# A change to a kernel

A Trainium2 kernel in Tile for eight cores. Each change is traced through the code before it is run; then its result is given, and at the end why.

## The inputs

From the reference program:

~~~python
D_MODEL = 1024
BATCH = 1
SEQ = 1024
DEPTH = 1
HEAD_DIM = 64
N_Q_HEADS = 8
N_KV_HEADS = 2
Q_PER_KV = N_Q_HEADS // N_KV_HEADS
ATTN_WIDTH = N_Q_HEADS * HEAD_DIM
KV_WIDTH = N_KV_HEADS * HEAD_DIM
WINDOW = 128
ATTN_BLOCK = WINDOW
CONV_WIDTH = D_MODEL // 2
CONV_KERNEL = 31
MIX_WIDTH = ATTN_WIDTH + CONV_WIDTH
IN_WIDTH = ATTN_WIDTH + 2 * KV_WIDTH + 2 * CONV_WIDTH
N_EXPERTS = 32
TOP_K = 4
D_EXPERT = D_MODEL
SWIGLU_LIMIT = 7.0
SWIGLU_ALPHA = 1.702
EXPERT_BLOCK = 128
RMS_EPS = 1e-5
LN_EPS = 1e-5
kernel_name = "hymba_conformer_swa_sink_moe"
_drawn_inputs = setup_float32
def setup_float32(seed: int = 0) -> dict:
    key = jax.random.key(0)
    ks = jax.random.split(key, 24)
    f32 = jnp.float32
    def nrm(k, shape, scale):
        return jax.random.normal(k, shape, f32) * scale
    L = DEPTH
    return {
        "x": nrm(ks[0], (BATCH, SEQ, D_MODEL), 1.0),
        "g_mix": 1.0 + nrm(ks[1], (L, D_MODEL), 0.02),
        "w_in": nrm(ks[2], (L, D_MODEL, IN_WIDTH), D_MODEL ** -0.5),
        "b_in": nrm(ks[3], (L, IN_WIDTH), 0.02),
        "sinks": nrm(ks[4], (L, N_Q_HEADS), 0.5),
        "w_dw": nrm(ks[5], (L, CONV_KERNEL, CONV_WIDTH), CONV_KERNEL ** -0.5),
        "b_dw": nrm(ks[6], (L, CONV_WIDTH), 0.02),
        "ln_g": 1.0 + nrm(ks[7], (L, CONV_WIDTH), 0.02),
        "ln_b": nrm(ks[8], (L, CONV_WIDTH), 0.02),
        "g_attn_out": 1.0 + nrm(ks[9], (L, ATTN_WIDTH), 0.02),
        "g_conv_out": 1.0 + nrm(ks[10], (L, CONV_WIDTH), 0.02),
        "w_out": nrm(ks[11], (L, MIX_WIDTH, D_MODEL), MIX_WIDTH ** -0.5),
        "b_out": nrm(ks[12], (L, D_MODEL), 0.02),
        "g_ffn": 1.0 + nrm(ks[13], (L, D_MODEL), 0.02),
        "w_router": nrm(ks[14], (L, D_MODEL, N_EXPERTS), D_MODEL ** -0.5),
        "b_router": nrm(ks[15], (L, N_EXPERTS), 0.01),
        "w1": nrm(ks[16], (L, N_EXPERTS, D_MODEL, 2 * D_EXPERT), D_MODEL ** -0.5),
        "b1": nrm(ks[17], (L, N_EXPERTS, 2 * D_EXPERT), 0.02),
        "w2": nrm(ks[18], (L, N_EXPERTS, D_EXPERT, D_MODEL), D_EXPERT ** -0.5),
        "b2": nrm(ks[19], (L, N_EXPERTS, D_MODEL), 0.02),
        "g_final": 1.0 + nrm(ks[20], (D_MODEL,), 0.02),
    }
def setup_float32(seed=0):
    import zlib
    import numpy as np
    out = dict(_drawn_inputs(seed))
    spreads = {}
    factors = {'sinks': 4.76, 'b_router': 2.713, 'b1': 6.849, 'b2': 7.955, 'g_final': 2.95}
    for name, (base, spread) in spreads.items():
        noise = np.random.default_rng([zlib.crc32(name.encode()), seed]).standard_normal(out[name].shape)
        drawn = base * np.exp(spread * noise) if base else spread * noise
        out[name] = __import__('jax').numpy.asarray(drawn.astype(out[name].dtype))
    for name, factor in factors.items():
        out[name] = (out[name] * factor).astype(out[name].dtype)
    return out
def setup_inputs():
    return {k: jnp.asarray(v).astype(jnp.bfloat16) for k, v in setup_float32(0).items()}
~~~

## The kernel

This version passes the check below. Parts that the changes do not touch are left out, as marked.

~~~python
import numpy as np
import ml_dtypes
from concourse import bass, mybir
from concourse.libnrt import ArmIdentity
from concourse.kernels.custom_comms.operand import get_peer_info
dt = mybir.dt
bf, f32, f16, i32, u32 = dt.bfloat16, dt.float32, dt.float16, dt.int32, dt.uint32
AF = mybir.ActivationFunctionType
ALU = mybir.AluOpType
AX = mybir.AxisListType
SH = ("core_a", "core_b", "hbm")
GROUPS = [list(range(8))]
CAP = 256
# ... lines 14 to 17 left out
        other = ArmIdentity(k, n=128)
# ... lines 19 to 27 left out
def kernel(tc, ins, outs):
    nc = tc.nc
    V, S, T, P = nc.vector, nc.scalar, nc.tensor, nc.gpsimd
    PSUM, DRAM = bass.MemoryType.PSUM, bass.MemoryType.DRAM
# ... lines 32 to 49 left out
    with ExitStack() as stk:
        keep = stk.enter_context(tc.tile_pool(name="keep", bufs=1))
        dpool = stk.enter_context(tc.tile_pool(name="dram", bufs=1, space=DRAM))
        wpool = stk.enter_context(tc.tile_pool(name="wp", bufs=1))
        h_all = dpool.tile([1024, 1024], bf, name="h_all")
        part = [dpool.tile([1280, 512], bf, name=f"part{i}") for i in range(2)]
        identf = keep.tile([128, 136], f32, name="identf")
        mhalf = keep.tile([128, 1], f32, name="mhalf")
        ident = keep.tile([128, 128], bf, name="ident")
        x_mid = keep.tile([128, 1024], f32, name="x_mid")
        gfinB = keep.tile([128, 1024], bf, name="gfinB")
        b1T = keep.tile([128, 2, 32], f32, name="b1T")
        b2s = keep.tile([32, 1024], bf, name="b2s")
        GT = keep.tile([32, 128], f16, name="GT")
        cnt_i = keep.tile([128, 4], i32, name="cnt_i")
        gidx = keep.tile([128, 8], u32, name="gidx")
        sidx = keep.tile([128, 8], u32, name="sidx")
        gate = keep.tile([128, 8], f32, name="gate")
        yr = [keep.tile([128, 1024], bf, name=f"yr{i}") for i in range(2)]
        sw = [keep.tile([128, 3, 2, 256], bf, name=f"sw{i}") for i in range(2)]
        SLOT = 8192
# ... lines 71 to 73 left out
        def here(shape, dtp, name):
            n = int(np.prod(shape[1:])) * mybir.dt.size(dtp)
            t = wpool.tile(shape, dtp, name=name, offset=BASE + cursor[0])
            cursor[0] += (n + 31) // 32 * 32
            return t
        def there(shape, dtp, name, off):
            return wpool.tile(shape, dtp, name=name, offset=BASE + off)
        w_in = wpool.tile([128, 8, 1792], bf, name="w_in", offset=6 * SLOT)
        diag = wpool.tile([128, 4, 31, 64], f16, name="diag", offset=10 * SLOT)
        w_out = wpool.tile([128, 8, 1024], bf, name="w_out", offset=12 * SLOT)
        xh = here([128, 1024], bf, "xh")
        xo = here([128, 1024], bf, "xo")
# ... lines 86 to 99 left out
        mixT = here([128, 8, 128], f16, "mixT")
        cnT = here([128, 4, 128], f16, "cnT")
        assert cursor[0] <= 32768
        cursor[0] = 32768
        zz = here([128, 4, 128], f32, "zz")
        tz = here([128, 4, 128], f32, "tz")
        zn = here([128, 512], f16, "zn")
        rows = here([1, 4864], bf, "rows")
# ... lines 108 to 114 stand in the diff
        b1r = here([32, 256], bf, "b1r")
        tid = here([128, 8], f32, "tid")
        ones_bf = here([128, 128], f16, "ones_bf")
        zt = here([128, 512], bf, "zt")
        perm = here([128, 128], f16, "perm")
        vT = here([128, 46], f32, "vT")
        wdT = here([128, 4, 32], f16, "wdT")
        gffnB = here([128, 1024], bf, "gffnB")
        wrf = here([128, 8, 32], f32, "wrf")
        hb = here([128, 2, 512], bf, "hb")
# ... lines 125 to 127 left out
        Vt = here([128, 8, 4, 3], f16, "Vt")
        ohss = [here([128, 256], f16, f"ohs{i}") for i in range(16)]
        smalls = here([128, 384], f32, "smalls")
        scur = [0]
        def small(n):
            a = scur[0]
            scur[0] += n
            assert scur[0] <= 384
            return smalls[:, a:a + n]
        xmg = there([128, 1024], f32, "xmg", 16384)
        xmT = there([128, 8, 128], f32, "xmT", 20480)
        def rstd_v(v, ssq, n, eps, pre=1.0):
            V.tensor_scalar(v, ssq, pre / n, eps, op0=ALU.mult, op1=ALU.add)
        def rstd_p(r, v):
            return P.tensor_tensor(r, v, mhalf[:], op=ALU.pow)
        def after(d, other, why):
            tc.add_manual_dep(d.ins, other.ins.name,
                              mybir.DependencyInfo(mybir.DependencyClass.Sync, mybir.DependencyReason.DATA), reason=why)
        wchunks = []
        prev = []
        gatekeeper = []
        def stream(out, in_):
            d = nc.sync.dma_start(out=out, in_=in_)
            if len(prev) >= 3:
                after(d, prev[-3], "keep the DMA queue short")
            if gatekeeper:
                after(d, gatekeeper[0], "let the routing exchange go first")
            prev.append(d)
        def load_chunk():
            i = len(wchunks)
            e, c = divmod(i, 6)
            slot = i if i < 19 else i - 19
            t = wpool.tile([128, 8, 512], bf, name=f"wc{i}", offset=slot * SLOT if slot < 14 else EXTRA + (slot - 14) * SLOT)
            if c < 4:
                src = ins["w1"][0, e].rearrange("(k p) f -> p k f", p=128)[:, :, c * 512:(c + 1) * 512]
            else:
                src = ins["w2"][0, e].rearrange("(k p) f -> p k f", p=128)[:, :, (c - 4) * 512:(c - 3) * 512]
            for h in range(2):
                stream(t[:, 4 * h:4 * h + 4, :], src[:, 4 * h:4 * h + 4, :])
            wchunks.append(t)
        with ExitStack() as sa:
            psA = sa.enter_context(tc.tile_pool(name="psA", bufs=1, space=PSUM))
            def tr(shape, dtp, name):
                return psA.tile(shape, dtp, name=name, tag="tr", bufs=2)
            def bank(shape, name, tag):
                return psA.tile(shape, f32, name=name, tag=tag)
            nc.sync.dma_start(out=xo[:], in_=ins["x"][0, bass.ds(pid * 128, 128), :])
            nc.sync.dma_start(out=xh[:], in_=ins["x"][0, bass.ds(((pid + 7) % 8) * 128, 128), :])
            offs = {}
            o = 0
            rowsrc = []
            for nme, src in (("b_v", ins["b_in"][0:1, 640:768]), ("sinks", ins["sinks"][0:1, :]),
                             ("b_dw", ins["b_dw"][0:1, :]),
                             ("b_out", ins["b_out"][0:1, :]), ("g_ffn", ins["g_ffn"][0:1, :]),
                             ("b_router", ins["b_router"][0:1, :]), ("g_final", ins["g_final"][:].unsqueeze(0))):
                n = src.shape[1]
                offs[nme] = (o, o + n)
                rowsrc.append((rows[0:1, o:o + n], src))
# ... lines 186 to 192 stand in the diff
                stream(w_in[:, :, a:b], w_in_r[:, :, a:b])
                if q >= 3:
                    dst, src = late.pop(0)
                    nc.sync.dma_start(out=dst, in_=src)
            for hf in range(4):
# ... lines 198 to 213 stand in the diff
            P.dma_start(out=rowsrc[2][0], in_=rowsrc[2][1])
            def row(nme, a=0, b=None):
                s, e = offs[nme]
                return rows[0:1, s + a:(s + b if b is not None else e)]
            sched = tc.manual_schedule(engines=COMPUTE)
            sa.enter_context(sched)
            lg = small(36)
            V.memset(mhalf[:], -0.5)
            V.memset(ones_bf[:], 1.0)
            V.memset(zt[:], 0.0)
            for t in sw:
                V.memset(t[:], 0.0)
            V.memset(lg, -3e38)
# ... lines 227 to 234 stand in the diff
            V.tensor_copy(ident[:], id16)
            V.tensor_copy(perm[:, 0:64], cbs[:, 64:128])
# ... lines 237 to 248 stand in the diff
            pows = []
            for i, xt in ((0, xo), (1, xh)):
                rstd_v(xv[:, i:i + 1], xssq[:, i:i + 1], 1024, 1e-5)
                pows.append(rstd_p(xr[:, i:i + 1], xv[:, i:i + 1]))
# ... lines 253 to 258 stand in the diff
                tpa = psA.tile([128, 8, 128], f16, name="tpa", tag=("c0", "c1")[i])
                for k in range(8):
                    T.transpose((tpd if k < 5 else tpa)[:, k, :], us[i][:, k * 128:(k + 1) * 128], id16)
                ts = slice(128, 256) if i == 0 else slice(0, 128)
                for k in range(5, 8):
                    S.activation(uTa[:, k - 5, ts], tpa[:, k, :], AF.Copy, scale=vT[:, k:k + 1])
                V.tensor_tensor(uTd[:, :, ts], tpd[:, 0:5, :], vT[:, 0:5].unsqueeze(2).to_broadcast([128, 5, 128]), op=ALU.mult)
            def make_diag(eng, c):
                eng.tensor_tensor(diag[:, c], id64.unsqueeze(1).to_broadcast([128, 31, 64]),
                                  wdT[:, c, 0:31].unsqueeze(2).to_broadcast([128, 31, 64]), op=ALU.mult)
            with tc.issue_after(pows[1].ins):
                make_diag(P, 2)
# ... lines 271 to 277 stand in the diff
                pv = bank([128, 128], "pv", tag)
                T.matmul(pv[:], lhsT=ones_bf[0:1, :], rhs=row("b_v"), start=True, stop=False)
                for k in range(8):
                    T.matmul(pv[:], lhsT=uT(k, ti * 128, ti * 128 + 128), rhs=w_in[:, k, 640:768], start=False, stop=k == 7)
                S.copy(vS[:, ti, :], pv[:])
            def q_proj(j, tag):
                pq = bank([128, 128], "pq", tag)
                for k in range(8):
                    T.matmul(pq[:], lhsT=w_in[:, k, j * 128:(j + 1) * 128], rhs=uT(k, 128, 256), start=k == 0, stop=k == 7)
                S.activation(qT[:, j, :], pq[:], AF.Identity, bias=qb[:, j:j + 1], scale=0.125)
            psk = tr([128, 512], f32, "psk")
            T.matmul(psk[:, 0:8], lhsT=ones_bf[0:1, :], rhs=row("sinks"), start=True, stop=True)
            S.copy(skB.rearrange("p (g b a) -> p g a b", g=2, b=2), psk[:, 0:8].rearrange("p (g a b) -> p g a b", g=2, a=2))
            v_proj(1, "c0")
            pk = bank([128, 256], "pk", "m0")
            for k in range(8):
                T.matmul(pk[:], lhsT=w_in[:, k, 512:640], rhs=uT(k), start=k == 0, stop=k == 7)
            S.activation(kT[:], pk[:], AF.Identity, bias=vT[:, 12:13])
            q_proj(0, "c1")
            q_proj(1, "m1")
            pks = bank([128, 256], "pks", "m0")
            T.matmul(pks[:], lhsT=perm[:], rhs=kT[:], start=True, stop=True)
            S.copy(kTs[:], pks[:])
            den, negm, es, mx, denh = small(8), small(8), small(8), small(8), small(8)
            def att_scores(g):
                sc = bank([128, 4, 256], "sc", "sc")
# ... lines 304 to 316 left out
                for j in range(4):
                    S.activation(prs[g][:, j, :], sc[:, j, :], AF.Exp, bias=negm[:, 4 * g + j:4 * g + j + 1],
                                 accum_out=den[:, 4 * g + j:4 * g + j + 1])
# ... lines 320 to 331 left out
            def conv_in(c, tags):
# ... lines 333 to 336 left out
                T.matmul(pg[:], lhsT=ones_bf[0:1, :], rhs=mask[0:1, 272:430], start=True, stop=False)
# ... lines 338 to 340 left out
                V.tensor_scalar(aa[:], pa[:], vT[:, 14 + c:15 + c], None, op0=ALU.add)
                S.activation(th[:], pg[:], AF.Tanh, bias=bgh[:, c:c + 1], scale=0.5)
                V.scalar_tensor_tensor(uc[:, c, :], th[:], 1.0, aa[:], op0=ALU.add, op1=ALU.mult)
            cvs = []
            def conv_taps(c):
                if c == 0:
                    for h in range(2):
                        cvs.append(bank([128, 4, 64], f"cv{h}", f"c{h}"))
                        T.matmul(cvs[h][:], lhsT=ones_bf[0:1, :],
                                 rhs=row("b_dw").rearrange("o (c h d) -> o c h d", c=4, h=2)[:, :, h, :], start=True, stop=False)
                for t in range(31):
                    for h in range(2):
                        hs = slice(64 * h, 64 * h + 64)
                        T.matmul(cvs[h][:, c, :], lhsT=uc[hs, c, t:t + 128], rhs=diag[hs, c, t, :],
                                 start=False, stop=(t == 30 and c == 3))
            flip = [0]
            def bcast(nme, a, b):
                p = bank([128, 512], "bc", f"m{flip[0] % 2}")
                flip[0] += 1
# ... lines 360 to 371 stand in the diff
            att_tr(1)
            av = bank([128, 512], "av", "sc")
            att_out(av, 0)
            conv_taps(0)
            S.activation(es, es, AF.Exp)
            att_out(av, 1)
            V.tensor_tensor(den, den, es, op=ALU.add)
            V.reciprocal(denh.rearrange("p (g a b) -> p g a b", g=2, a=2), den.rearrange("p (g b a) -> p g a b", g=2, b=2))
            V.tensor_tensor(an[:].rearrange("p (h d) -> p h d", h=8), av[:].rearrange("p (h d) -> p h d", h=8),
                            denh.unsqueeze(2).to_broadcast([128, 8, 64]), op=ALU.mult)
            conv_taps(1)
            bssq, bv, br_ = small(2), small(2), small(2)
            S.activation(sq[:, 0:512], an[:], AF.Square, accum_out=bssq[:, 0:1])
            tpb = tr([128, 8, 128], f16, "tpb")
            for k in range(4):
# ... lines 387 to 399 stand in the diff
                for k in range(4):
                    T.matmul(PAf[:, hf * 512:(hf + 1) * 512], lhsT=mixT[:, k, :],
                             rhs=w_out[:, k, hf * 512:(hf + 1) * 512], start=k == 0, stop=k == 3)
            for hf in range(2):
                S.copy(gffnB[:, hf * 512:(hf + 1) * 512], bcast("g_ffn", hf * 512, hf * 512 + 512))
            for hf in range(2):
# ... lines 406 to 411 stand in the diff
                V.bn_stats(st[:, 6 * h:6 * h + 6], cvs[h][:].rearrange("p a b -> p (a b)"))
            V.bn_aggr(mv, st.rearrange("p (a b) -> p a b", a=2))
            rstd_v(lv, mv[:, 1:2], 1.0, 1e-5)
            rstd_p(rl, lv)
            S.copy(brB, bcast("b_router", 0, 32))
            b1ps = tr([128, 1024], bf, "b1ps")
            for g in range(2):
                T.transpose(b1ps[:, g * 32:(g + 1) * 32], b1r[:, g::2], ident[0:32, 0:32])
            V.tensor_scalar(b1T[:, 0, :], b1ps[:, 0:32], 0.0, None, op0=ALU.add)
            V.tensor_scalar(b1T[:, 1, :], b1ps[:, 32:64], 1.0, None, op0=ALU.add)
            znv = zn[:].rearrange("p (c h d) -> p c h d", c=4, h=2)
# ... lines 423 to 428 stand in the diff
                    T.transpose(zts[i][:, c, :], zn[:, c * 128:(c + 1) * 128], id16)
            for c in range(4):
# ... lines 431 to 451 stand in the diff
            V.tensor_scalar(rc, br_[:, 1:2], 0.5, None, op0=ALU.mult)
            tfs = []
            for hf in range(2):
                sl = slice(hf * 512, (hf + 1) * 512)
                V.scalar_tensor_tensor(x_mid[:, sl], pos[hf][:], rc, xb[:, sl], op0=ALU.mult, op1=ALU.add)
                tf = tr([128, 4, 128], f32, "tf")
# ... lines 458 to 475 stand in the diff
            V.max(m8, lg[:, 0:32])
            V.tensor_scalar(nm0, m8[:, 0:1], -1.0, None, op0=ALU.mult)
            S.activation(g4, m8[:, 0:4], AF.Exp, bias=nm0, accum_out=gs_)
            S.activation(e32, lg[:, 0:32], AF.Exp, bias=nm0)
            V.memset(m8[:, 4:8], -3e38)
            V.match_replace(lgr, m8, lg, 3e38)
# ... lines 482 to 487 stand in the diff
                hv = h_all[:, :].rearrange("t (a d) -> a t d", a=2)
                incs = []
                incs.append(cc.remote_dma_broadcast_einops(hv[0], hb[:, 0, :], remote_sem=cc.sems[0], repeat="R p f -> S (R p) f"))
                incs.append(cc.remote_dma_broadcast_einops(Gr[:], G[:], remote_sem=cc.sems[1], rearrange="R p (S j) -> S p R j"))
                incs.append(cc.remote_dma_broadcast_einops(hv[1], hb[:, 1, :], remote_sem=cc.sems[2], repeat="R p f -> S (R p) f"))
                cc.wait_inc(cc.sems[1], incs[1], acquire=[Gr[:]])
# ... lines 494 to 511 stand in the diff
                         rhs=mb[:, r:r + 1, :].to_broadcast([128, 8 - r, 4]), start=False, stop=r == 7)
            V.tensor_scalar(Vt[:, :, :, 1], Gr[:], 1.0, None, op0=ALU.mult)
# ... lines 514 to 541 stand in the diff
                load_chunk()
            sm.enter_context(tc.manual_schedule(engines=COMPUTE))
            def shapes(eng, hi):
                out = []
                for e in range(4):
                    n = eng.value_load(cnt_i[0:1, e:e + 1], min_val=1, max_val=hi)
                    reg = eng.shape_register(e)
                    eng.move_shape([reg], [((1, n),)])
                    out.append(reg)
                return out
            def gather(e):
                for m in range(2):
                    P.indirect_dma_start(out=xg[(e % 2) * 2 + m][:], out_offset=None, in_=h_all[:, :],
                                         in_offset=bass.IndirectOffsetOnAxis(ap=gidx[:, e * 2 + m:e * 2 + m + 1], axis=0))
            def transposes(e):
                for m in range(2):
                    g = xg[(e % 2) * 2 + m]
                    tp = psM.tile([128, 8, 128], bf, name="tpm", tag="tpm", bufs=2)
                    for k in range(8):
                        T.transpose(tp[:, k, :], g[:, k * 128:(k + 1) * 128], ident[:])
                    (V.tensor_copy if m == 0 else S.copy)(xTs[e % 2][:, :, m * 128:(m + 1) * 128], tp[:])
            pending = []
            def drain():
                while pending:
                    pending.pop(0)()
            def mm1(e, p):
                ac, xT = act[e % 2], xTs[e % 2]
                w = wchunks[e * 6 + p]
                ph = [psM.tile([128, 2, 256], f32, name=f"ph{g}", tag=f"ph{g}", bufs=2) for g in range(2)]
                for i in range(2):
                    for g in range(2):
                        for k in range(8):
                            c0 = i * 256 + g
                            T.matmul(ph[g][:, i, :].shape_from_register(shT[e]), lhsT=w[:, k, c0:c0 + 255:2],
                                     rhs=xT[:, k, :].shape_from_register(shT[e]), start=k == 0, stop=k == 7)
                a, b, c = (sw[p % 2][:, q] for q in range(3))
                for i in range(2):
                    bc = e * 8 + 2 * p + i
                    V.tensor_scalar(a[:, i, :].shape_from_register(shV[e]), ph[0][:, i, :].shape_from_register(shV[e]),
                                    b1T[:, 0, bc:bc + 1], 7.0, op0=ALU.add, op1=ALU.min)
                    S.activation(b[:, i, :].shape_from_register(shS[e]), ph[1][:, i, :].shape_from_register(shS[e]), AF.Identity,
                                 bias=b1T[:, 1, bc:bc + 1])
                    S.activation(c[:, i, :].shape_from_register(shS[e]), a[:, i, :].shape_from_register(shS[e]), AF.Sigmoid, scale=1.702)
                drain()
                def rest():
                    V.tensor_scalar(b, b, 8.0, -6.0, op0=ALU.min, op1=ALU.max)
# ... lines 588 to 626 stand in the diff
            transposes(0)
# ... lines 628 to 633 stand in the diff
                    drain()
# ... lines 635 to 646 stand in the diff
            ob = wpool.tile([128, 4, 256], bf, name="ob", offset=10 * SLOT + 4096)
            sqf = wpool.tile([128, 512], bf, name="sqf", offset=11 * SLOT)
# ... lines 649 to 668 stand in the diff
                        V.tensor_scalar(ob[:, q, :], x2[:, q * 256:q * 256 + 256], rf, None, op0=ALU.mult)
                    else:
                        S.activation(ob[:, q, :], x2[:, q * 256:q * 256 + 256], AF.Copy, scale=rf)
                for arm in tc.SwitchCoreId([ET.Pool, ET.SP], n=128):
# ... lines 673 to 684 left out
~~~

## The check

Each version is built for the chip and then run in the instruction-level simulator with its race detector on. The run must end, and the outputs must be finite and agree with the reference within bounds. A version can fail by a data race, a semaphore race, a deadlock, NaN or inf, wrong values, a read of memory that it has not written, or a refusal by the build. The simulator fills memory that was never written with NaN and refuses most reads of bytes that still belong to an earlier tile. Tile gives a tile its slot at its first write; tiles of one tag take their slots in the order in which the code first writes them, while other ready work may be reordered; a deadlock over slots is found when the kernel is built.

## Change 1, to the kernel above

~~~diff
--- before.py
+++ after.py
@@ -108,7 +108,8 @@
         sq = here([128, 1024], bf, "sq")
         cbs = here([128, 576], f16, "cbs")
         id16, upper, iota, id64 = cbs[:, 0:128], cbs[:, 128:256], cbs[:, 256:512], cbs[:, 512:576]
-        vr = here([46, 128], bf, "vr")
+        vr = here([22, 128], bf, "vr")
+        vr2 = here([24, 128], bf, "vr2")
         wd = here([31, 512], bf, "wd")
         mask = here([128, 430], bf, "mask")
         wr = here([128, 8, 32], bf, "wr")
@@ -186,7 +187,8 @@
                 o += n
             w_in_r = ins["w_in"][0].rearrange("(k p) f -> p k f", p=128)
             w_out_r = ins["w_out"][0].rearrange("(k p) f -> p k f", p=128)
-            late = [(dst, src) for dst, src in rowsrc[3:]] + [
+            late = [(vr2[a:b, :], ins[nme][0].rearrange("(a b) -> a b", b=128)) for a, b, nme in (
+                (0, 4, "g_attn_out"), (4, 8, "g_conv_out"), (8, 16, "g_ffn"), (16, 20, "ln_g"), (20, 24, "ln_b"))] + rowsrc[3:] + [
                 (identf[:], cf_t[:, :]), (wr[:], ins["w_router"][0].rearrange("(k p) e -> p k e", p=128)),
                 (tid[:], tid_t[:, :]), (b1r[:], ins["b1"][0].rearrange("e (c n) -> (e c) n", n=256)), (b2s[:], ins["b2"][0])]
             for q, (a, b) in enumerate(((512, 768), (0, 256), (256, 512), (768, 1024), (1280, 1536), (1024, 1280), (1536, 1792))):
@@ -198,16 +200,17 @@
                 stream(w_out[:, hf * 2:hf * 2 + 2, :], w_out_r[:, hf * 2:hf * 2 + 2, :])
                 dst, src = late.pop(0)
                 nc.sync.dma_start(out=dst, in_=src)
-            for _ in range(3):
+            for _ in range(5):
                 load_chunk()
-                if late:
-                    dst, src = late.pop(0)
-                    nc.sync.dma_start(out=dst, in_=src)
+                for _ in range(2):
+                    if late:
+                        dst, src = late.pop(0)
+                        nc.sync.dma_start(out=dst, in_=src)
             assert not late
-            for _ in range(3):
-                load_chunk()
+            for hf in range(2):
+                for q in range(2):
+                    stream(part[hf][640 * q:640 * q + 640, :].rearrange("(k p) d -> p k d", p=128), zt[:].unsqueeze(1).to_broadcast([128, 5, 512]))
             P.dma_start(out=wd[:], in_=ins["w_dw"][0])
-            P.dma_start(out=vr[30:38, :], in_=ins["g_ffn"][0].rearrange("(a b) -> a b", b=128))
             for dst, src in rowsrc[:2]:
                 P.dma_start(out=dst, in_=src)
             P.dma_start(out=mask[:], in_=mask_t[bass.ds(nc.gpsimd.partition_id() * 128, 128), :])
@@ -227,8 +230,7 @@
             V.memset(mb[:], 0.0)
             V.memset(Vt[:, :, :, 2], 1.0)
             nc.scalar.dma_start(out=cbs[:], in_=cb_t[:, :])
-            for a, b, src in ((0, 8, ins["g_mix"][0]), (8, 22, ins["b_in"][0, :]), (22, 26, ins["g_attn_out"][0]),
-                              (26, 30, ins["g_conv_out"][0]), (38, 42, ins["ln_g"][0]), (42, 46, ins["ln_b"][0])):
+            for a, b, src in ((0, 8, ins["g_mix"][0]), (8, 22, ins["b_in"][0, :])):
                 nc.scalar.dma_start(out=vr[a:b, :], in_=src.rearrange("(a b) -> a b", b=128))
             warm = small(1)
             S.activation(warm, mhalf[:], AF.Tanh)
@@ -237,12 +239,18 @@
             V.tensor_copy(perm[:, 64:128], cbs[:, 0:64])
             def uT(k, a=0, b=256):
                 return uTd[:, k, a:b] if k < 5 else uTa[:, k - 5, a:b]
+            wsc = bank([128, 4, 256], "wsc", "sc")
+            def busy(n, to=None, cols=256):
+                to = wsc[:].rearrange("p a b -> p (a b)")[:, 0:cols] if to is None else to
+                for _ in range(n):
+                    T.matmul(to, lhsT=ones_bf[:], rhs=zt[:, 0:cols], start=True, stop=True)
+            busy(14)
             vps = tr([128, 1024], bf, "vps")
-            T.transpose(vps[:, 0:46], vr[0:46, :], ident[0:46, 0:46])
+            T.transpose(vps[:, 0:22], vr[0:22, :], ident[0:22, 0:22])
             xssq, xv, xr = small(2), small(2), small(2)
             for i, xt in ((0, xo), (1, xh)):
                 S.activation(sq[:], xt[:], AF.Square, accum_out=xssq[:, i:i + 1])
-            V.tensor_copy(vT[:], vps[:, 0:46])
+            V.tensor_copy(vT[:, 0:22], vps[:, 0:22])
             wps = tr([128, 1024], bf, "wps")
             for c in range(4):
                 T.transpose(wps[:, c * 32:c * 32 + 31], wd[:, c * 128:(c + 1) * 128], ident[0:31, 0:31])
@@ -253,6 +261,7 @@
                 if i == 0:
                     V.tensor_scalar(wdT[:, :, 0:31], wps[:, 0:128].rearrange("p (c t) -> p c t", c=4)[:, :, 0:31], 0.5, None, op0=ALU.mult)
                 V.tensor_scalar(us[i][:], xt[:], xr[:, i:i + 1], None, op0=ALU.mult)
+            busy(8)
             bgh, qb, lnh, skB, brB = small(4), small(4), small(8), small(8), small(32)
             for i in range(2):
                 tpd = psA.tile([128, 8, 128], f16, name="tpd", tag=("m0", "m1")[i])
@@ -271,7 +280,6 @@
                 make_diag(P, 3)
             V.tensor_scalar(bgh, vT[:, 18:22], 0.5, None, op0=ALU.mult)
             V.tensor_scalar(qb, vT[:, 8:12], 0.125, None, op0=ALU.mult)
-            V.tensor_scalar(lnh, vT[:, 38:46], 0.5, None, op0=ALU.mult)
             make_diag(V, 0)
             make_diag(V, 1)
             def v_proj(ti, tag):
@@ -360,12 +368,16 @@
                 T.matmul(p[:, 0:b - a], lhsT=ones_bf[0:1, :], rhs=row(nme, a, b), start=True, stop=True)
                 return p[:, 0:b - a]
             v_proj(0, "c0")
+            vps2 = tr([128, 1024], bf, "vps2")
             att_scores(0)
             q_proj(2, "c1")
             q_proj(3, "m1")
             conv_in(0, ("c0", "m0"))
             att_scores(1)
             conv_in(1, ("c1", "m1"))
+            T.transpose(vps2[:, 0:24], vr2[0:24, :], ident[0:24, 0:24])
+            V.tensor_copy(vT[:, 22:46], vps2[:, 0:24])
+            V.tensor_scalar(lnh, vT[:, 38:46], 0.5, None, op0=ALU.mult)
             att_tr(0)
             conv_in(2, ("c0", "m0"))
             conv_in(3, ("c1", "m1"))
@@ -387,13 +399,17 @@
                 T.transpose(tpb[:, k, :], an[:, k * 128:(k + 1) * 128], id16)
             V.tensor_tensor(mixT[:, 0:4, :], tpb[:, 0:4, :], vT[:, 22:26].unsqueeze(2).to_broadcast([128, 4, 128]), op=ALU.mult)
             rstd_v(bv[:, 0:1], bssq[:, 0:1], 512, 1e-5)
-            rstd_p(br_[:, 0:1], bv[:, 0:1])
+            rap = rstd_p(br_[:, 0:1], bv[:, 0:1])
             ra = br_[:, 0:1]
             xb = x_mid
             for hf in range(2):
                 sl = slice(hf * 512, (hf + 1) * 512)
                 V.tensor_tensor(xb[:, sl], bcast("b_out", hf * 512, hf * 512 + 512), xo[:, sl], op=ALU.add)
             conv_taps(2)
+            yT = [there([128, 8, 256], bf, f"yT{i}", 8192 + 4096 * i) for i in range(2)]
+            with tc.issue_after(rap.ins):
+                for i in range(2):
+                    P.memset(yT[i][:], 0.0)
             PA = bank([128, 4, 256], "PA", "sc")
             PAf = PA[:].rearrange("p a b -> p (a b)")
             for hf in range(2):
@@ -406,6 +422,7 @@
                 sl = slice(hf * 512, (hf + 1) * 512)
                 V.scalar_tensor_tensor(xb[:, sl], PAf[:, sl], ra, xb[:, sl], op0=ALU.mult, op1=ALU.add)
             V.tensor_tensor(wrf[:], wr[:], vT[:, 30:38].unsqueeze(2).to_broadcast([128, 8, 32]), op=ALU.mult)
+            V.tensor_copy(Vt[:, :, :, 0], tid[:].unsqueeze(2).to_broadcast([128, 8, 4]))
             conv_taps(3)
             st, mv, lv, rl, nb = small(12), small(2), small(1), small(1), small(1)
             for h in range(2):
@@ -423,6 +440,8 @@
             V.tensor_scalar(nb, mv[:, 0:1], rl, -1.0, op0=ALU.mult, op1=ALU.mult)
             S.activation(znv[:, :, 1, :], cvs[1][:], AF.Identity, bias=nb, scale=rl)
             V.tensor_scalar(znv[:, :, 0, :], cvs[0][:], mv[:, 0:1], rl, op0=ALU.subtract, op1=ALU.mult)
+            wm = bank([128, 512], "wm", "m0")
+            busy(14, to=wm[:, 0:256])
             zts = [psA.tile([128, 8, 128], f16, name=f"zt{i}", tag=f"m{i}") for i in range(2)]
             for c in range(4):
                 for i in range(2):
@@ -431,21 +450,22 @@
                 S.activation(tz[:, c, :], zts[0][:, c, :], AF.Tanh, bias=lnh[:, 4 + c:5 + c], scale=lnh[:, c:c + 1])
                 V.tensor_scalar(zz[:, c, :], zts[1][:, c, :], vT[:, 38 + c:39 + c], vT[:, 42 + c:43 + c], op0=ALU.mult, op1=ALU.add)
             sqT = sq[:, 0:512].rearrange("p (c t) -> p c t", c=4)
+            ss2, ssm, rv, rm = small(2), small(1), small(1), small(1)
+            pos = [bank([128, 512], "po", f"c{hf}") for hf in range(2)]
+            pss = tr([128, 512], f32, "pss")
+            busy(12, to=pos[0][:, 0:256])
             for q in range(2):
                 qs = slice(2 * q, 2 * q + 2)
                 V.scalar_tensor_tensor(cnT[:, qs, :], tz[:, qs, :], 1.0, zz[:, qs, :], op0=ALU.add, op1=ALU.mult)
                 V.tensor_tensor(mixT[:, 4 + 2 * q:6 + 2 * q, :], cnT[:, qs, :],
                                 vT[:, 26 + 2 * q:28 + 2 * q].unsqueeze(2).to_broadcast([128, 2, 128]), op=ALU.mult)
                 S.activation(sqT[:, qs, :], cnT[:, qs, :], AF.Square)
-            ss2, ssm, rv, rm = small(2), small(1), small(1), small(1)
-            pos = [bank([128, 512], "po", f"c{hf}") for hf in range(2)]
-            pss = tr([128, 512], f32, "pss")
-            for k in range(4, 8):
-                T.matmul(pos[0][:], lhsT=mixT[:, k, :], rhs=w_out[:, k, 0:512], start=k == 4, stop=k == 7)
-            for c in range(4):
-                T.matmul(pss[:, 0:1], lhsT=sqT[:, c, :], rhs=ones_bf[:, 0:1], start=c == 0, stop=c == 3)
-            for k in range(4, 8):
-                T.matmul(pos[1][:], lhsT=mixT[:, k, :], rhs=w_out[:, k, 512:1024], start=k == 4, stop=k == 7)
+                if q == 1:
+                    for c in range(4):
+                        T.matmul(pss[:, 0:1], lhsT=sqT[:, c, :], rhs=ones_bf[:, 0:1], start=c == 0, stop=c == 3)
+                for hf in range(2):
+                    for k in range(4 + 2 * q, 6 + 2 * q):
+                        T.matmul(pos[hf][:], lhsT=mixT[:, k, :], rhs=w_out[:, k, hf * 512:(hf + 1) * 512], start=k == 4, stop=k == 7)
             rstd_v(bv[:, 1:2], pss[:, 0:1], 512, 1e-5, pre=0.25)
             rstd_p(br_[:, 1:2], bv[:, 1:2])
             rc = small(1)
@@ -458,18 +478,17 @@
                 tfs.append(tf)
                 for k in range(4):
                     T.transpose(tf[:, k, :], x_mid[:, (4 * hf + k) * 128:(4 * hf + k + 1) * 128], identf[:, 0:128])
-            S.activation(sq[:, 0:512], x_mid[:, 0:512], AF.Square, accum_out=ss2[:, 0:1])
-            S.copy(xmT[:, 0:4, :], tfs[0][:])
-            S.activation(sq[:, 512:1024], x_mid[:, 512:1024], AF.Square, accum_out=ss2[:, 1:2])
-            V.tensor_tensor(xmg[:, 0:512], x_mid[:, 0:512], gffnB[:, 0:512], op=ALU.mult)
-            V.tensor_copy(xmT[:, 4:8, :], tfs[1][:])
+            for hf in range(2):
+                S.activation(sq[:, hf * 512:(hf + 1) * 512], x_mid[:, hf * 512:(hf + 1) * 512], AF.Square, accum_out=ss2[:, hf:hf + 1])
+                V.tensor_copy(xmT[:, 4 * hf:4 * hf + 4, :], tfs[hf][:])
+                if hf == 0:
+                    V.tensor_scalar(ssm, ss2[:, 0:1], 1.0 / 1024, 1e-5, op0=ALU.mult, op1=ALU.add)
+            V.tensor_scalar(rv, ss2[:, 1:2], 1.0 / 1024, ssm, op0=ALU.mult, op1=ALU.add)
+            rstd_p(rm, rv)
             pl = bank([128, 512], "pl", "m0")
             for k in range(8):
                 T.matmul(pl[:, 0:32], lhsT=xmT[:, k, :], rhs=wrf[:, k, :], start=k == 0, stop=k == 7)
-            V.tensor_tensor(ssm, ss2[:, 0:1], ss2[:, 1:2], op=ALU.add)
-            rstd_v(rv, ssm, 1024, 1e-5)
-            rstd_p(rm, rv)
-            V.tensor_tensor(xmg[:, 512:1024], x_mid[:, 512:1024], gffnB[:, 512:1024], op=ALU.mult)
+            V.tensor_tensor(xmg[:, 0:512], x_mid[:, 0:512], gffnB[:, 0:512], op=ALU.mult)
             S.activation(hb[:, 0, :], xmg[:, 0:512], AF.Copy, scale=rm)
             m8, nm0, lgr, g4, e32, gs_ = small(8), small(1), small(36), small(4), small(32), small(1)
             V.scalar_tensor_tensor(lg[:, 0:32], pl[:, 0:32], rm, brB, op0=ALU.mult, op1=ALU.add)
@@ -482,6 +501,7 @@
             V.reciprocal(gs_, gs_)
             V.tensor_scalar(lgr[:, 0:32], lgr[:, 0:32], 1e38, gs_, op0=ALU.is_gt, op1=ALU.mult)
             g_route = V.tensor_tensor(G[:], lgr[:, 0:32], e32, op=ALU.mult)
+            V.tensor_tensor(xmg[:, 512:1024], x_mid[:, 512:1024], gffnB[:, 512:1024], op=ALU.mult)
             S.activation(hb[:, 1, :], xmg[:, 512:1024], AF.Copy, scale=rm)
             S.activation(warm, mhalf[:], AF.Sigmoid)
             with tc.collective(replica_groups=GROUPS, shared_outs=[h_all[:], Gr[:]], sems=3) as cc:
@@ -494,18 +514,18 @@
                 cc.wait_inc(cc.sems[0], incs[0], acquire=[h_all[:]])
                 cc.wait_inc(cc.sems[2], incs[2], acquire=[h_all[:]])
             xg = [there([128, 1024], bf, f"xg{i}", 2048 * i) for i in range(4)]
-            yT = [there([128, 8, 256], bf, f"yT{i}", 8192 + 4096 * i) for i in range(2)]
             xTs = [there([128, 8, 256], bf, f"xT{i}", 16384 + 4096 * i) for i in range(2)]
             act = [there([128, 8, 256], bf, f"act{i}", 24576 + 4096 * i) for i in range(2)]
-            V.memset(yT[0][:], 0.0)
-            V.tensor_copy(Vt[:, :, :, 0], tid[:].unsqueeze(2).to_broadcast([128, 8, 4]))
             pgt = bank([128, 128], "pgt", "m1")
             T.transpose(pgt[0:32, :], G[:], identf[:, 0:128])
             S.copy(GT[:], pgt[0:32, :])
-            for hf in range(2):
-                S.copy(gfinB[:, hf * 512:(hf + 1) * 512], bcast("g_final", hf * 512, hf * 512 + 512))
+            pg0, pg1 = bank([128, 512], "pg0", "c0"), tr([128, 512], f32, "pg1")
+            for hf, pgf in enumerate((pg0, pg1)):
+                T.matmul(pgf[:], lhsT=ones_bf[0:1, :], rhs=row("g_final", hf * 512, hf * 512 + 512), start=True, stop=True)
+                S.copy(gfinB[:, hf * 512:(hf + 1) * 512], pgf[:])
+            sl = bank([128, 36], "sl", "c1")
+            busy(8, to=PAf[:, 0:256])
             V.tensor_scalar(mb[:, 0:8, :], Gr[:], 0.0, None, op0=ALU.is_gt)
-            sl = bank([128, 36], "sl", "c1")
             T.matmul(sl[:], lhsT=upper, rhs=mb[:].rearrange("p r j -> p (r j)"), start=True, stop=False)
             for r in range(8):
                 T.matmul(sl[:, (r + 1) * 4:36].rearrange("p (r j) -> p r j", j=4), lhsT=ones_bf[:],
@@ -514,28 +534,36 @@
             slf, cntf, vld, tokf = small(32), small(4), small(8), small(8)
             V.scalar_tensor_tensor(slf, mb[:, 0:8, :].rearrange("p r j -> p (r j)"), -4096.0, sl[:, 0:32], op0=ALU.mult, op1=ALU.add)
             V.tensor_scalar(slf, slf, 4096.0, None, op0=ALU.add)
-            pidx = bank([128, 4, 2, 3], "pidx", "m0")
-            for j in range(4):
+            def slots_oh(j):
                 for r in range(8):
                     V.tensor_scalar(ohss[(j % 2) * 8 + r][:], iota, slf[:, r * 4 + j:r * 4 + j + 1], None, op0=ALU.is_equal)
+            def slots_mm(j, px):
                 for m in range(2):
                     for r in range(8):
-                        T.matmul(pidx[:, j, m], lhsT=ohss[(j % 2) * 8 + r][:, m * 128:(m + 1) * 128], rhs=Vt[:, r, j], start=r == 0, stop=r == 7)
+                        T.matmul(px[:, m, :], lhsT=ohss[(j % 2) * 8 + r][:, m * 128:(m + 1) * 128], rhs=Vt[:, r, j], start=r == 0, stop=r == 7)
+            def slots_idx(j, px):
                 js = slice(2 * j, 2 * j + 2)
-                if j == 0:
-                    V.tensor_scalar(cntf, sl[:, 32:36], 1.0, float(CAP), op0=ALU.max, op1=ALU.min)
-                    V.tensor_copy(cnt_i[:], cntf)
-                g_slots = V.tensor_copy(gidx[:, js], pidx[:, j, :, 0])
-                if j == 1:
-                    gatekeeper.append(g_slots)
-            V.tensor_copy(gate[:].rearrange("p (j m) -> p j m", m=2), pidx[:, :, :, 1])
-            V.tensor_scalar(vld.rearrange("p (j m) -> p j m", m=2), pidx[:, :, :, 2], -1.0, 1.0, op0=ALU.mult, op1=ALU.add)
-            V.tensor_copy(tokf.rearrange("p (j m) -> p j m", m=2), pidx[:, :, :, 0])
-            V.tensor_tensor(vld, vld, identf[:, 128:136], op=ALU.mult)
-            V.tensor_tensor(sidx[:], vld, tokf, op=ALU.add)
-            V.memset(yT[1][:], 0.0)
-            for hf in range(2):
-                stream(part[hf][:, :].rearrange("(k p) d -> p k d", p=128), zt[:].unsqueeze(1).to_broadcast([128, 10, 512]))
+                return V.tensor_copy(gidx[:, js], px[:, :, 0])
+            def slots_rest(j, px):
+                js = slice(2 * j, 2 * j + 2)
+                V.tensor_copy(gate[:, js], px[:, :, 1])
+                V.tensor_scalar(vld[:, js], px[:, :, 2], -1.0, 1.0, op0=ALU.mult, op1=ALU.add)
+                V.tensor_tensor(vld[:, js], vld[:, js], identf[:, 128 + 2 * j:130 + 2 * j], op=ALU.mult)
+                V.tensor_tensor(sidx[:, js], vld[:, js], px[:, :, 0], op=ALU.add)
+            px0, px1 = (bank([128, 2, 3], f"px{j}", f"m{j}") for j in range(2))
+            slots_oh(0)
+            slots_mm(0, px0)
+            V.tensor_scalar(cntf, sl[:, 32:36], 1.0, float(CAP), op0=ALU.max, op1=ALU.min)
+            V.tensor_copy(cnt_i[:], cntf)
+            slots_oh(1)
+            slots_idx(0, px0)
+            slots_mm(1, px1)
+            gate1 = slots_idx(1, px1)
+            slots_rest(0, px0)
+            slots_rest(1, px1)
+            gatekeeper.append(g_route)
+            load_chunk()
+            gatekeeper[0] = gate1
         with ExitStack() as sm:
             psM = sm.enter_context(tc.tile_pool(name="psM", bufs=1, space=PSUM, reuse_waits="tile"))
             while len(wchunks) < 24:
@@ -588,39 +616,43 @@
                     V.tensor_tensor(b, a, b, op=ALU.mult)
                     V.tensor_tensor(ac[:, 2 * p:2 * p + 2, :], b, c, op=ALU.mult)
                 pending.append(rest)
-            def mm2(e):
+            def mm2(e, hf, q):
                 ac, yt = act[e % 2], yT[e % 2]
-                for hf in range(2):
-                    w = wchunks[e * 6 + 4 + hf]
-                    for q in range(2):
-                        py = psM.tile([128, 2, 256], f32, name="py", tag="py", bufs=2)
-                        for a in range(2):
-                            dt_ = 2 * q + a
-                            for ft in range(8):
-                                T.matmul(py[:, a, :].shape_from_register(shT[e]), lhsT=w[:, ft, dt_ * 128:(dt_ + 1) * 128],
-                                         rhs=ac[:, ft, :].shape_from_register(shT[e]), start=ft == 0, stop=ft == 7)
-                            S.activation(yt[:, hf * 4 + dt_, :].shape_from_register(shS[e]), py[:, a, :].shape_from_register(shS[e]), AF.Copy)
-            def put(e):
+                w = wchunks[e * 6 + 4 + hf]
+                py = psM.tile([128, 2, 256], f32, name="py", tag="py", bufs=2)
+                for a in range(2):
+                    dt_ = 2 * q + a
+                    for ft in range(8):
+                        T.matmul(py[:, a, :].shape_from_register(shT[e]), lhsT=w[:, ft, dt_ * 128:(dt_ + 1) * 128],
+                                 rhs=ac[:, ft, :].shape_from_register(shT[e]), start=ft == 0, stop=ft == 7)
+                for a in range(2):
+                    S.activation(yt[:, hf * 4 + 2 * q + a, :].shape_from_register(shS[e]), py[:, a, :].shape_from_register(shS[e]), AF.Copy)
+            def put(e, hf):
                 yt = yT[e % 2]
-                for hf in range(2):
-                    first = None
-                    for m in range(2):
-                        tp = psM.tile([128, 8, 128], bf, name="tpm", tag="tpm", bufs=2)
-                        for k in range(4):
-                            T.transpose(tp[:, k, :], yt[:, hf * 4 + k, m * 128:(m + 1) * 128], ident[:])
-                        y = yr[m][:, hf * 512:(hf + 1) * 512]
-                        gcol = gate[:, e * 2 + m:e * 2 + m + 1]
-                        yin = tp[:, 0:4, :].rearrange("p a b -> p (a b)")
-                        if m == 0:
-                            S.activation(y, yin, AF.Copy, scale=gcol)
-                        else:
-                            V.tensor_scalar(y, yin, gcol, None, op0=ALU.mult)
-                        d = P.indirect_dma_start(out=part[hf][:, :], out_offset=bass.IndirectOffsetOnAxis(ap=sidx[:, e * 2 + m:e * 2 + m + 1], axis=0),
-                                                 in_=y, in_offset=None, compute_op=ALU.add)
-                        if first is None:
-                            first = d
-                        else:
-                            tc.declare_no_dep(d.ins, first.ins.name, reason="the two blocks of one expert hold different tokens")
+                first = None
+                for m in range(2):
+                    tp = psM.tile([128, 8, 128], bf, name="tpm", tag="tpm", bufs=2)
+                    for k in range(4):
+                        T.transpose(tp[:, k, :], yt[:, hf * 4 + k, m * 128:(m + 1) * 128], ident[:])
+                    y = yr[m][:, hf * 512:(hf + 1) * 512]
+                    gcol = gate[:, e * 2 + m:e * 2 + m + 1]
+                    yin = tp[:, 0:4, :].rearrange("p a b -> p (a b)")
+                    if m == 1:
+                        S.activation(y, yin, AF.Copy, scale=gcol)
+                    else:
+                        V.tensor_scalar(y, yin, gcol, None, op0=ALU.mult)
+                    d = P.indirect_dma_start(out=part[hf][:, :], out_offset=bass.IndirectOffsetOnAxis(ap=sidx[:, e * 2 + m:e * 2 + m + 1], axis=0),
+                                             in_=y, in_offset=None, compute_op=ALU.add)
+                    if first is None:
+                        first = d
+                    else:
+                        tc.declare_no_dep(d.ins, first.ins.name, reason="the two blocks of one expert hold different tokens")
+            def slots_late(j):
+                px = psM.tile([128, 2, 3], f32, name="px", tag="py", bufs=2)
+                slots_oh(j)
+                slots_mm(j, px)
+                slots_idx(j, px)
+                slots_rest(j, px)
             gather(0)
             gather(1)
             shT, shV, shS = shapes(T, CAP), shapes(V, CAP), shapes(S, CAP)
@@ -628,6 +660,8 @@
             mm1(0, 0)
             for e in range(4):
                 for p in range(1, 4):
+                    if e == 0 and p < 3:
+                        slots_late(p + 1)
                     mm1(e, p)
                 if e < 3:
                     transposes(e + 1)
@@ -635,12 +669,13 @@
                     mm1(e + 1, 0)
                     if e + 2 < 4:
                         gather(e + 2)
-                if e == 3:
-                    drain()
-                mm2(e)
-                put(e)
-        with ExitStack() as sf:
-            psF = sf.enter_context(tc.tile_pool(name="psF", bufs=1, space=PSUM, reuse_waits="tile"))
+                    mm2(e, 0, 0)
+                    mm2(e, 0, 1)
+                    mm2(e, 1, 0)
+                    put(e, 0)
+                    mm2(e, 1, 1)
+                    put(e, 1)
+            drain()
             Ys = [wpool.tile([128, 8, 512], bf, name=f"Y{hf}", offset=(6 + hf) * SLOT) for hf in range(2)]
             fin = wpool.tile([128, 4, 8, 256], bf, name="fin", offset=8 * SLOT)
             x2 = wpool.tile([128, 1024], f32, name="x2", offset=10 * SLOT)
@@ -649,20 +684,36 @@
             sfin = wpool.tile([128, 8], f32, name="sfin", offset=11 * SLOT + 4096)
             ss, sm_, fv, rf = sfin[:, 0:2], sfin[:, 2:3], sfin[:, 3:4], sfin[:, 4:5]
             with tc.collective(replica_groups=GROUPS, shared_outs=[Ys[0][:], Ys[1][:], fin[:]], sems=6) as cc:
+                mm2(3, 0, 0)
+                mm2(3, 0, 1)
+                mm2(3, 1, 0)
+                put(3, 0)
+                mm2(3, 1, 1)
+                put(3, 1)
+                pfs = []
                 for hf in range(2):
                     inc = cc.remote_dma_broadcast_einops(Ys[hf][:], part[hf][0:1024, :], remote_sem=cc.sems[hf], rearrange="R (S p) f -> S p R f")
                     cc.wait_inc(cc.sems[hf], inc, acquire=[Ys[hf][:]])
+                    pf = psM.tile([128, 512], f32, name="pf", tag=f"ph{hf}", bufs=2)
+                    pfs.append(pf)
+                    T.matmul(pf[:], lhsT=identf[:, 0:128], rhs=x_mid[:, hf * 512:(hf + 1) * 512], start=True, stop=False)
+                    T.matmul(pf[:], lhsT=GT[:], rhs=b2s[:, hf * 512:(hf + 1) * 512], start=False, stop=False)
                 for hf in range(2):
                     sl = slice(hf * 512, (hf + 1) * 512)
-                    pf = psF.tile([128, 512], f32, name="pf", tag="pf", bufs=2)
-                    T.matmul(pf[:], lhsT=identf[:, 0:128], rhs=x_mid[:, sl], start=True, stop=False)
-                    T.matmul(pf[:], lhsT=GT[:], rhs=b2s[:, sl], start=False, stop=False)
+                    pf = pfs[hf]
                     for r in range(8):
                         T.matmul(pf[:], lhsT=ident[:], rhs=Ys[hf][:, r, :], start=False, stop=r == 7)
+                    if hf == 0:
+                        pw = psM.tile([128, 512], f32, name="pw", tag="py", bufs=2)
+                        for r in range(8):
+                            T.matmul(pw[:], lhsT=ident[:], rhs=Ys[0][:, r, :], start=True, stop=True)
                     S.activation(sqf[:], pf[:], AF.Square, accum_out=ss[:, hf:hf + 1])
-                    V.tensor_tensor(x2[:, sl], pf[:], gfinB[:, sl], op=ALU.mult)
-                V.tensor_tensor(sm_, ss[:, 0:1], ss[:, 1:2], op=ALU.add)
-                rstd_v(fv, sm_, 1024, 1e-5)
+                    if hf == 0:
+                        V.tensor_tensor(x2[:, sl], pf[:], gfinB[:, sl], op=ALU.mult)
+                        V.tensor_scalar(sm_, ss[:, 0:1], 1.0 / 1024, 1e-5, op0=ALU.mult, op1=ALU.add)
+                    else:
+                        V.tensor_scalar(fv, ss[:, 1:2], 1.0 / 1024, sm_, op0=ALU.mult, op1=ALU.add)
+                        V.tensor_tensor(x2[:, sl], pf[:], gfinB[:, sl], op=ALU.mult)
                 rstd_p(rf, fv)
                 for q in range(4):
                     if q % 2 == 0:
~~~

### Trace

1. Hunks in order.
 - `vr` shrinks to 22 rows and `vr2` of 24 rows is added.
 - `late` gains five `vr2` loads.
 - Prefetch: five chunks with two late pops each, then four `stream` calls that fill `part` from `zt`. The Pool load of `vr[30:38]` goes.
 - ACT loads only `vr[0:22]`.
 - `busy` matmuls go to `wsc` (tag "sc"), later to `wm`, `pos[0]` and `PAf`.
 - `vps2` (tag "tr") fills `vT[:, 22:46]`; `lnh` moves behind it.
 - `yT` is declared early and memset on Pool; the `Vt` column 0 copy moves up.
 - Conv output matmuls are interleaved by `q`; the RMS sum is refactored.
 - `xmg`'s second half moves later.
 - Routing is split into `slots_*` with `px0`, `px1` and `slots_late`.
 - The zero fill at the end of phase A is removed; `gatekeeper` becomes `g_route`, then `gate1`.
 - `mm2`/`put` are split by half; expert 3's share enters the last collective; `psF` gives way to `psM` tags.

2. Sizes and late loads. `vr` and `vr2` each take 256 bytes per partition, so growth is 256 bytes, too small for a sum. `rowsrc` has seven entries, so `rowsrc[3:]` has four; `late` has 5 + 4 + 5 = 14. Pops: q = 3..6 takes 4, `for hf in range(4)` takes 4, and the five chunk trips take 2, 2, 2, 0, 0. That empties it, so `assert not late` holds. The row ranges 0-4, 4-8, 8-16, 16-20, 20-24 cover `vr2[0:24]` fully.

3. Column map of `vT`. Old rows were 22:26 g_attn_out, 26:30 g_conv_out, 30:38 g_ffn, 38:42 ln_g, 42:46 ln_b. `vr2` keeps that order at offset 22. Are any columns from 22 up read before the second copy? The readers are `mixT` at 22:26, `wrf` at 30:38, `lnh` and `zz`; all stand after `V.tensor_copy(vT[:, 22:46], vps2[:, 0:24])`. `bgh` and `qb` read columns below 22. This closes.

4. The zero fill. Its new place is:
 `stream(part[hf][640 * q:640 * q + 640, :]..., zt[:].unsqueeze(1).to_broadcast([128, 5, 512]))`.
 Trips: hf 0, q 0 covers rows 0-639 of `part[0]`; q 1 covers 640-1279; then the same for `part[1]`. 640 rows make 5 groups of 128, matching the shape. The destination is fully covered.

5. Who writes `zt` before that read? The printed writer is `V.memset(zt[:], 0.0)`. It stands after `P.dma_start(out=rowsrc[2][0], ...)`, after the `sched` line and after `V.memset(ones_bf[:], 1.0)`. The new streams stand directly after `assert not late`, before `P.dma_start(out=wd[:], ...)`. So the read of `zt` is traced first and the memset second. In the version before, the same stream came at the end of phase A, long after the memset.

6. Can a dependency turn this round? Dependencies are taken from the access history in trace order. At the stream call `zt` has no earlier write, so no read-after-write edge exists. The later memset gets a write-after-read edge: it must wait until the four DMAs have read `zt`. That fixes the order the wrong way. `stream` adds only waits on `prev[-3]`, which are chunk or fill DMAs; `gatekeeper` is still empty there. Nothing ties these DMAs to VectorE's zeros.

7. Could a hidden line write `zt` first? It is created by `here([128, 512], bf, "zt")`; only lines 125 to 127 are left out between that block and the `Vt` tile, in a run of tile declarations. No printed line there writes it, and the surviving memset is its initialisation. A tile also receives its slot at its first write, so at the DMA's turn it has no owned bytes. The four DMAs therefore read bytes never written, NaN in the simulator, or a tile not yet given its bytes. If it ran on, `part` would start as NaN and each scatter with `compute_op=ALU.add` would keep it NaN.

8. `busy` operands. `busy(14)` reads `ones_bf` and `zt[:, 0:256]` after both memsets in trace order. `wsc` is 4096 bytes, two banks, under the tag "sc" that `sc` reuses; nothing reads it. 256 fp32 columns are 1024 bytes, inside one bank. `busy(12, to=pos[0][:, 0:256])` sets and overwrites before `pos[0]`'s own first matmul with `start=k == 4`. The Trainium skill's PSUM page says that the first matmul of a group clears the bits of its bank and overwrites, and matmuls keep program order on TensorE, so no residue stays.

9. Interleaved groups. `pos[0]` has tag c0, `pos[1]` has c1 and `pss` has "tr", which are separate banks. k runs 4, 5 in q = 0 and 6, 7 in q = 1, with the start at 4 and the stop at 7. Sound. The refactored sum: `ssm` = ss0/1024 + 1e-5, then `rv` = ss1/1024 + `ssm`, equal to the old value.

10. Early `yT`. It covers BASE + 8192 to 16384 while phase A tiles of the left-out lines 86 to 99 live below 32768. Which of them lie there is not printed, so this remains open. `Pool` may write it, since it is SBUF.

11. Late routing. `slots_late(2)` and `slots_late(3)` run at e = 0, p = 1 and 2, before `gather(2)` at e = 0's end. They read `ohss`, `iota`, `Vt` and `slf` after the load calls of chunks 14 to 18 at `EXTRA` are traced; the value of `EXTRA` is left out, so overlap is undecided. Tag "py" has two buffers, enough for `px` beside no open `py`. psM keeps tpm 2 + ph0 2 + ph1 2 + py 2 = 8 banks; `pf` and `pw` reuse those tags.

12. Weighing. The DMA from `zt` stands before the only printed writer of `zt` on every schedule, since trace order decides the edge. It comes in the first part of the kernel, ahead of the possible troubles of steps 10 and 11. The forecast is a read of memory that was never written, with NaN in the outputs as the consequence if the read itself were let through.

Verdict before the run: it reads memory that it has not written, or goes out of bounds (chance of passing: 5 in 100).

### Result

The version read memory that it had not written, or went out of bounds.

~~~text
concourse.bass_interp.WorkerFailure: Worker process crashed during simulation: 1 (exit code 1), 2 (exit code 1), 3 (exit code 1), 4 (exit code 1), 5 (exit code 1), 6 (exit code 1), 7 (exit code 1), 8 (exit code 1)
Worker 1 raised RuntimeError: Attempt to read data for sbuf tensor zt_162 (id: 61) accessed memory that's uninitialized
(The other workers' errors are in this exception's `raised`, and on stderr.)
~~~

## Trying a fix

Steps 5 to 7 found this fault: the message's uninitialized tensor `zt_162` is the tile `zt`, source of the four `stream(part[hf][640 * q...` calls. The repair must trace them after `V.memset(zt[:], 0.0)`; moving them there keeps their place in the SP order.

~~~diff
--- before.py
+++ after.py
@@ -208,7 +208,4 @@
                         nc.sync.dma_start(out=dst, in_=src)
             assert not late
-            for hf in range(2):
-                for q in range(2):
-                    stream(part[hf][640 * q:640 * q + 640, :].rearrange("(k p) d -> p k d", p=128), zt[:].unsqueeze(1).to_broadcast([128, 5, 512]))
             P.dma_start(out=wd[:], in_=ins["w_dw"][0])
             for dst, src in rowsrc[:2]:
@@ -225,4 +222,7 @@
             V.memset(ones_bf[:], 1.0)
             V.memset(zt[:], 0.0)
+            for hf in range(2):
+                for q in range(2):
+                    stream(part[hf][640 * q:640 * q + 640, :].rearrange("(k p) d -> p k d", p=128), zt[:].unsqueeze(1).to_broadcast([128, 5, 512]))
             for t in sw:
                 V.memset(t[:], 0.0)
~~~

Each fill now has a read-after-write edge on the memset, and no other `nc.sync` call is printed between the two places, so the chain through `prev[-3]` stays the same. The fills stand inside the manual schedule, as the old fill at the end of phase A did. What remains is a second fault hidden so far, likely around the early `yT`, the late slots with chunks at `EXTRA`, or the last collective. Chance of passing: 77 in 100.

The patched version passed the check.

The two versions differ only in where the fills are traced, and with the fills after the memset the outputs agree with the reference in the simulator; the patched version was not run on a chip. The patch cures the fault. It keeps the early, split fill before the end of phase A and adds only the wait that the data needs. Tracing the memset ahead of the four `stream` calls should give the same edge. The suspected second faults did not show; no run tested those hunks alone.

## Why change 1 failed

Tile builds dependencies from the access history as the code is traced, so a read traced before the first write gets no wait for it; the later memset can only be made to follow the read. That rule comes from the framework. Before the change the fill stood near the end of phase A, behind the memset in the code, and that order protected it.

A chip would be harmed too. The DMA would copy whatever SBUF held into `part`, onto which `compute_op=ALU.add` accumulates, and rows 0 to 1023 are broadcast into `Ys` and summed into the output. Not run on a chip.

The trace in hindsight. Steps 5 to 7 decided it, and they hold.

Step 3 is false in its list of readers: it leaves out `vT[:, 26 + 2 * q:28 + 2 * q]`, which scales the second half of `mixT` with columns 26 to 29. That read also stands after the copy into `vT[:, 22:46]`, so the conclusion of step 3 holds.

Steps 10 and 11 rested on left-out lines (the tiles under `yT`, the value of `EXTRA`). The patched version keeps both placements and passed, which settles them for the simulator.

To carry over. When an instruction that reads a tile is moved earlier in the code, check that the write whose data it needs still stands before it, since dependencies follow the order in which the code is traced.
